# A change to a kernel

A Trainium2 kernel in Tile. Each change is traced through the code before it is run; then its result is given, and at the end why.

## The inputs

From the reference program:

~~~python
D_MODEL = 1024
BATCH = 1
SEQ = 1024
DEPTH = 2
D_MIX = D_MODEL
GROUP_W = D_MIX // 4
HEAD_DIM = 64
EPS = 1e-6
NEG_INF = -1e30
MLA_HEADS = GROUP_W // HEAD_DIM
MLA_NOPE = 64
MLA_ROPE = 32
MLA_V = GROUP_W // MLA_HEADS
MLA_Q_RANK = GROUP_W
MLA_KV_RANK = GROUP_W // 2
ROPE_THETA = 10000.0
Q_BLOCK = 128
S5_GROUP_CH = 16
S5_GROUPS = GROUP_W // S5_GROUP_CH
S5_STATE = 64
S5_DT_MIN = 1e-3
S5_DT_MAX = 1e-1
DIL_HEADS = GROUP_W // HEAD_DIM
DIL_PAIRS = ((128, 1), (512, 4), (2048, 16))
T5_BUCKETS = 32
T5_MAX_DIST = 2048
DN_HEADS = GROUP_W // HEAD_DIM
DN_DK = HEAD_DIM
DN_DV = HEAD_DIM
DN_CONV = 4
DN_CHUNK = 64
DN_DT_MIN = 1e-3
DN_DT_MAX = 1e-1
FFN_HIDDEN = -(-8 * D_MODEL // (3 * 256)) * 256
IN_SPLITS = (MLA_Q_RANK, MLA_KV_RANK, MLA_ROPE, GROUP_W, 3 * GROUP_W, 3 * GROUP_W, DN_HEADS, DN_HEADS, GROUP_W)
IN_COLS = MLA_Q_RANK + MLA_KV_RANK + MLA_ROPE + 8 * GROUP_W + 2 * DN_HEADS
kernel_name = 'hybrid_parallel_mixer_trunk'
~~~

The reference program's inputs, by name, type and shape:

~~~text
x: float32 [1, 1024, 1024]
attn_norm: float32 [2, 1024]
w_in: float32 [2, 1024, 2472]
w_out: float32 [2, 1024, 1024]
mla_q_norm: float32 [2, 256]
mla_kv_norm: float32 [2, 128]
mla_w_uq: float32 [2, 256, 384]
mla_w_ukv: float32 [2, 128, 512]
mla_qk_q: float32 [2, 96]
mla_qk_k: float32 [2, 96]
s5_lambda_re: float32 [2, 16, 64]
s5_lambda_im: float32 [2, 16, 64]
s5_log_dt: float32 [2, 16]
s5_b_re: float32 [2, 16, 64, 16]
s5_b_im: float32 [2, 16, 64, 16]
s5_c_re: float32 [2, 16, 16, 64]
s5_c_im: float32 [2, 16, 16, 64]
s5_d: float32 [2, 256]
s5_w_glu: float32 [2, 256, 512]
dil_q_norm: float32 [2, 64]
dil_k_norm: float32 [2, 64]
t5_bias: float32 [32, 4]
dn_conv: float32 [2, 4, 768]
dn_a_log: float32 [2, 4]
dn_dt_bias: float32 [2, 4]
dn_o_norm: float32 [2, 64]
ffn_norm: float32 [2, 1024]
ffn_w1: float32 [2, 1024, 2816]
ffn_w3: float32 [2, 1024, 2816]
ffn_w2: float32 [2, 2816, 1024]
~~~

## The kernel

This version passes the check below. Parts that the changes do not touch are left out, as marked.

~~~python
import math
from contextlib import ExitStack
import numpy as np
import concourse.bass as bass
from concourse import mybir
F32 = mybir.dt.float32
F32R = mybir.dt.float32r
I32 = mybir.dt.int32
BF16 = mybir.dt.bfloat16
AF = mybir.ActivationFunctionType
ALU = mybir.AluOpType
AX = mybir.AxisListType
PSUM = bass.MemoryType.PSUM
DRAM = bass.MemoryType.DRAM
P = 128
D = 1024
S = 1024
NT = S // P
KT = D // P
DEPTH = 2
HID = 2816
NHID = HID // P
IN_COLS = 2472
# ... lines 24 to 29 stand in the diff
    ("lvl2", 128), ("lvl4", 128), ("lvl8", 128), ("lvl16", 128),
    ("lvl1c", 32), ("eyec", 32), ("blk", 4), ("bones", 2), ("cos", 128), ("sin", 128),
# ... lines 32 to 38 left out
NZ = 1152
def _constants():
# ... lines 41 to 60 left out
    for nm, f in (("cos", np.cos), ("sin", np.sin)):
# ... lines 62 to 76 left out
    lnc = np.where(cnt > 0, np.log(np.maximum(cnt, 1)), NEG).astype(np.float32)
    lnc = np.broadcast_to(lnc, (4, NZ)).copy()
    flip = np.ascontiguousarray(np.eye(128, dtype=np.float32)[::-1])
    return cst, onehot, lnc, flip
class Trunk:
    def __init__(self, ctx, tc, a, dbg=None):
        self.tc, self.nc, self.a, self.dbg = tc, tc.nc, a, dbg
        nc = self.nc
        E = ctx.enter_context
        self.cp = E(tc.tile_pool(name="cp", bufs=1))
        self.sp = E(tc.tile_pool(name="sp", bufs=6))
# ... lines 88 to 95 stand in the diff
        self.dq = 0
        cst = self.cp.tile([P, NCST], F32, name="cst")
# ... lines 98 to 104 left out
    def nm(self, s):
        self.n += 1
        return f"{s}_{self.n}"
    def blk(self, s, shape=(P, 512), dt=F32):
        return self.bp.tile(list(shape), dt, tag="b", name=self.nm(s))
    def ablk(self, s, shape=(P, 512), dt=F32):
# ... lines 111 to 120 stand in the diff
        return self.rawp.tile(list(shape), F32, tag="r", name=self.nm(s))
    def small(self, w, s="s", tag=None, bufs=None, dt=F32):
        return self.sp.tile([P, w], dt, tag=tag or f"s{w}", name=self.nm(s), bufs=bufs)
    def ps(self, s="ps", k="x"):
        return self.pp[k].tile([P, 512], F32, tag=k, name=self.nm(s))
    def pb(self, s="pb"):
        return self.ps(s, "b")
    def dma(self, out, in_, eng=None):
        (eng or self.nc.sync).dma_start(out=out, in_=in_)
    def mm(self, out, l, r, st=True, sp=True):
        self.nc.tensor.matmul(out, l, r, start=st, stop=sp)
    def mm3(self, out, l, r, st, sp):
        self.mm(out, l[0], r[0], st, False)
        self.mm(out, l[0], r[1], False, False)
        self.mm(out, l[1], r[0], False, sp)
    def tr(self, out, in_):
        k = in_.shape[0]
        self.nc.tensor.transpose(out, in_, self.ident[:k, :k])
    def tt(self, out, x, y, op, eng=None):
        (eng or self.nc.vector).tensor_tensor(out, x, y, op)
    def mul(self, out, x, y, eng=None):
        self.tt(out, x, y, ALU.mult, eng)
    def add(self, out, x, y, eng=None):
        self.tt(out, x, y, ALU.add, eng)
    def sub(self, out, x, y, eng=None):
        self.tt(out, x, y, ALU.subtract, eng)
    def ts(self, out, x, s1, op0, s2=None, op1=None, eng=None):
        if op1 is None:
            (eng or self.nc.vector).tensor_scalar(out, x, s1, None, op0)
        else:
            (eng or self.nc.vector).tensor_scalar(out, x, s1, s2, op0, op1)
    def stt(self, out, x, s, y, op0, op1, eng=None):
        (eng or self.nc.vector).scalar_tensor_tensor(out, x, s, y, op0, op1)
    def act(self, out, in_, f=AF.Copy, **k):
        self.nc.scalar.activation(out, in_, f, **k)
# ... lines 156 to 158 left out
    def rsqrt(self, x, w, pool=False):
# ... lines 160 to 167 left out
        for _ in range(3):
# ... lines 169 to 182 left out
    def bc(self, x, mid, last):
        return x.unsqueeze(2).broadcast_to([x.shape[0], mid, last])
    def bcm(self, x, mid):
        return x.unsqueeze(1).broadcast_to([x.shape[0], mid, x.shape[1]])
    def row(self, ap, w, parts=P):
        return bass.AP(ap.tensor, ap.offset, [[0, parts], [1, w]])
    def dump(self, name, ap):
        if self.dbg is not None and name in self.dbg:
            self.dma(self.dbg[name], ap)
    def weights(self, src, s):
        shape = list(src.shape)
        r = self.raw(s, shape)
        self.dma(r, src)
        if len(shape) == 2:
            cut = [r[:, c:c + 512] for c in range(0, shape[1], 512)]
            per, w = 1, min(512, shape[1])
        else:
            w = shape[2]
            per = max(1, 512 // w)
            cut = [r[:, k:k + per, :] for k in range(0, shape[1], per)]
        out = []
        for x in cut:
            hi, lo = self.wblk(s + "h", x.shape, F32R), self.wblk(s + "l", x.shape, F32R)
            self.split(hi, lo, x)
            if len(shape) == 2:
                out.append((hi, lo))
            else:
# ... lines 210 to 217 stand in the diff
            self.act(n[c], src[c], AF.Square, accum_out=ss[:, c:c + 1])
        x = self.small(1, "x")
# ... lines 220 to 243 stand in the diff
        ws = []
        for k in range(0, KT, kk):
            ws += self.weights(w[:, k:k + kk, :], "wi")
            yield 0.01
        for t in range(NT):
            ps = self.pb("pr")
            for k in range(KT):
                self.mm3(ps[:, :n], self.stat(nT, t, k), ws[k], k == 0, k == KT - 1)
            done(t, ps[:, :n])
            yield 24 * n / 2400
    def proj_feat(self, l, nT, c0, done):
        w = self.a["w_in"][l][:, c0:c0 + P].rearrange("(k p) c -> p k c", p=P)
        ws = self.weights(w, "wf")
        for hf in range(2):
            ps = self.pb("pf")
            for k in range(KT):
# ... lines 260 to 286 stand in the diff
                    x0 = (7 - i) * P + c0
                    nc.vector.tensor_tensor_reduce(lg[c][:, :w], ps[:, :w], bias(h)[:, x0:x0 + w],
                                                   1.0, NEG, ALU.add, ALU.max, m[:, c:c + 1])
                pss.append((ps, w))
            nm = self.small(1, "nm")
# ... lines 292 to 296 left out
            for c, (ps, w) in enumerate(pss):
                src = ps[:, :w] if bias is None else lg[c][:, :w]
                acc = ls[i][:, e:e + 1] if nch == 1 else l2[:, c:c + 1]
                self.act(lg[c][:, :w], src, AF.Exp, accum_out=acc, bias=nm, scale=scale)
            if nch == 2:
# ... lines 302 to 316 stand in the diff
                    nc.vector.tensor_copy(pT[:, :w * P], ps[:, :w * P])
# ... lines 318 to 357 stand in the diff
        self.dma(tb[:32, :], a["t5_bias"])
# ... lines 359 to 384 stand in the diff
        for g, src in ((gq, self.a["dil_q_norm"]), (gk, self.a["dil_k_norm"])):
            for o in (0, 64):
# ... lines 387 to 441 stand in the diff
        self.dma(g[:, :256], self.row(a["mla_q_norm"][l], 256))
        self.dma(g[:, 256:], self.row(a["mla_kv_norm"][l], 128))
# ... lines 444 to 447 left out
        for n, src in enumerate((a["mla_qk_q"][l], a["mla_qk_k"][l])):
# ... lines 449 to 453 left out
            Sn = rt[:, 256:512].rearrange("p (t d) -> p t d", t=NT)
            cos = self.c["cos"].rearrange("p (t d) -> p t d", t=NT)
            sin = self.c["sin"].rearrange("p (t d) -> p t d", t=NT)
            self.mul(C[:, :, 0:16], cos, self.bcm(gr[:, 0:16], NT))
            self.mul(C[:, :, 16:32], cos, self.bcm(gr[:, 16:32], NT))
            self.mul(Sn[:, :, 0:16], sin, self.bcm(gr[:, 16:32], NT))
            self.ts(Sn[:, :, 0:16], Sn[:, :, 0:16], -1.0, ALU.mult)
# ... lines 461 to 474 stand in the diff
        self.mul(tmp[:, :, 0:16], x[:, :, 16:32], self.bcm(Sn[:, t, 0:16], H))
        self.mul(tmp[:, :, 16:32], x[:, :, 0:16], self.bcm(Sn[:, t, 16:32], H))
        self.mul(out, x, self.bcm(C[:, t, :], H))
        self.add(out, out, tmp)
    def mla_qkv(self, l):
        nc, a = self.nc, self.a
# ... lines 481 to 500 stand in the diff
            self.act(junk[:, 0:256], c[:, 0:256], AF.Square, accum_out=ss[:, 0:1])
            self.act(junk[:, 256:384], c[:, 256:384], AF.Square, accum_out=ss[:, 1:2])
            x = self.small(2, "mx")
# ... lines 504 to 508 left out
            pt = self.ps("mtr", "t")
            for k in range(3):
                self.tr(pt[:, k * P:(k + 1) * P], cn[:, k * P:(k + 1) * P])
# ... lines 512 to 522 stand in the diff
            s2, s3 = self.mblk("ms2"), self.mblk("ms3")
            self.act(s2[:, 0:384], pq[:, :384], AF.Square)
            self.act(s3[:, 0:256].rearrange("p (h d) -> p h d", h=4), kv[:, :, 0:64], AF.Square)
# ... lines 526 to 539 left out
            self.rope(t, 0, qn[:, :, 64:96], qr, tmp)
            self.act(qn[:, :, 64:96], qr)
# ... lines 542 to 568 stand in the diff
        kf = self.small(w, "ekf", tag=tag + "f", bufs=1)
# ... lines 570 to 629 left out
        def done(j):
            def f(hf, ps):
                x, y = self.mblk("cX"), self.blk("yT")
                X[j, hf] = x
                self.yT[j][hf] = y
                self.act(x, ps)
                self.act(y, x, scale=cw[:, 3, j:j + 1])
                for m in (1, 2, 3):
                    w = cw[:, 3 - m, j:j + 1]
                    self.stt(y[:, m:], x[:, :512 - m], w, y[:, m:], ALU.mult, ALU.add)
                    if hf:
                        self.stt(y[:, :m], X[j, 0][:, 512 - m:], w, y[:, :m], ALU.mult, ALU.add)
                self.act(y, y, AF.Silu)
            return f
# ... lines 644 to 651 left out
        on = self.small(64, "on", tag="on", bufs=1)
        self.dma(on, self.row(self.a["dn_o_norm"][l], 64))
        def done(t, ps):
            self.nc.vector.tensor_copy(self.ab[:, t, :], ps[:, 0:8])
            g = self.mblk("gate", (P, 256))
            self.act(g, ps[:, 8:264], AF.Silu)
            g3 = g.rearrange("p (h d) -> p h d", h=4)
            self.mul(g3, g3, self.bcm(on, 4), self.nc.gpsimd)
            self.dma(self.gD[t * P:(t + 1) * P, :], g)
# ... lines 661 to 670 left out
        sp = self.softplus(x, 32, "sp")
# ... lines 672 to 680 left out
        ps = self.ps("gs")
# ... lines 682 to 689 left out
        dS = self.small(16, "dS", tag="dS", bufs=1).rearrange("p (t c) -> p t c", t=NT)
        for o in range(2):
            nc.vector.tensor_copy(dS[o * 64:o * 64 + 64], dl[o * 64:o * 64 + 64, :, o::2])
        self.dS = dS
# ... lines 694 to 703 left out
        ss = self.small(64, "ssqk", tag="ssqk", bufs=1)
# ... lines 705 to 714 left out
    def dn_prep(self, t):
        nc = self.nc
        h4 = lambda x, d=None: x.rearrange("p (h d) -> p h d", h=4)
        kv = self.ps("kvt", "s")
# ... lines 719 to 726 left out
        Gm, E = self.ablk("Gm"), self.ablk("E")
# ... lines 728 to 739 left out
        hp = lambda h: slice((h % 2) * 64, (h % 2) * 64 + 64)
# ... lines 741 to 761 left out
        Tf, UU = Gm, self.ablk("UU")
# ... lines 763 to 794 left out
        for o in (0, 64):
            hi, lo = slice(o + 32, o + 64), slice(o, o + 32)
# ... lines 797 to 825 left out
        for h in range(4):
            self.mm(pw[hp(h), (h // 2) * P:(h // 2 + 1) * P], kbe[:, h * 64:(h + 1) * 64], U3[:, h, :])
# ... lines 828 to 834 stand in the diff
        c2 = lambda x: x.rearrange("p (c d) -> p c d", c=2)
        hs = lambda x, h: x[:, h * 64:(h + 1) * 64]
        Sh = lambda h: self.S[hp(h), (h // 2) * 64:(h // 2 + 1) * 64]
        if t:
            for e in range(2):
                pw = self.ps("ws")
# ... lines 841 to 845 left out
        pkv = self.ps("pkv")
        if t < NT - 1:
            for h in range(4):
                self.mm(pkv[hp(h), (h // 2) * 64:(h // 2 + 1) * 64], hs(kd, h), hs(vn, h))
        po = self.ps("po")
        for h in range(4):
            self.mm(hs(po, h), AT[:, h * P:(h + 1) * P], hs(vn, h))
        Z = self.mblk("oz", (P, 2, 256))
        z = Z[:, 0, :]
        if t:
            for e in range(2):
                p1 = self.ps("po1")
                for h in (e, e + 2):
                    self.mm(hs(p1, h // 2), self.dn_feat(h // 2, t)[hp(h)], Sh(h))
                self.mul(h4(z)[:, e::2, :], c2(p1[:, :128]), self.bc(self.eg[:, t, e::2], 2, 64))
            self.add(z, z, po[:, :256])
        else:
            nc.vector.tensor_copy(z, po[:, :256])
        if t < NT - 1:
            Sn = self.small(128, "S", tag="dnS", bufs=2)
            if t:
                s3 = Sn.rearrange("p (c d) -> p c d", c=2)
                self.mul(s3, self.S.rearrange("p (c d) -> p c d", c=2), self.bc(self.dS[:, t, :], 2, 64), nc.gpsimd)
                self.add(Sn, Sn, pkv[:, :128])
            else:
                nc.vector.tensor_copy(Sn, pkv[:, :128])
            self.S = Sn
        yield
        self.act(Z[:, 1, :], z, AF.Square)
        s4 = self.small(4, "os")
# ... lines 876 to 882 left out
        r = self.rsqrt(s4, 4, True)
        self.mul(r, r, rq)
        self.mul(h4(z), h4(z), self.bc(r, 4, 64))
# ... lines 886 to 892 stand in the diff
        self.dn_params(l)
        yield 1
        yield from self.dn_prep(0)
# ... lines 896 to 909 stand in the diff
        lr, li, ld = [self.small(n, "s5p", tag="s5" + k, bufs=1) for k in ("lr", "li", "ld")]
        for l in range(DEPTH):
            for o in range(2):
# ... lines 913 to 915 left out
                src = a["s5_log_dt"][l]
                self.dma(ld[d], bass.AP(src.tensor, src.offset + o, [[0, 64], [2, 8]]))
        T = lambda k: self.small(n, "s5t", tag="s5" + k, bufs=1)
# ... lines 919 to 979 left out
        for _ in range(2):
# ... lines 981 to 992 left out
    def s5_piece(self, l, q):
        nc, a = self.nc, self.a
        NG = 2
# ... lines 996 to 998 left out
        pr, pi = Pr[:, gs, :], Pi[:, gs, :]
# ... lines 1000 to 1003 left out
        for n, nm in enumerate(("s5_b_re", "s5_b_im")):
# ... lines 1005 to 1008 left out
        for n, nm in enumerate(("s5_c_re", "s5_c_im")):
# ... lines 1010 to 1080 left out
        px = self.ps("s5x", "s")
        for n in range(2):
            for g in range(4):
                o, gp = g % 2, g // 2
                hp = slice(o * 64, o * 64 + 64)
# ... lines 1086 to 1109 left out
        for o in range(2):
            py = self.ps("s5y", "s")
            hp = slice(o * 64, o * 64 + 64)
# ... lines 1113 to 1125 left out
        if q % 2:
            ys = []
            for th in range(2):
                yh, yl = self.ablk("s5yh", dt=F32R), self.ablk("s5yl", dt=F32R)
                pt = self.ps("s5t", "s")
                for t in range(4):
                    self.tr(pt[:, t * P:(t + 1) * P], self.s5k[th][:, t, :])
                self.act(yh, pt)
                self.sub(yl, pt, yh.bitcast(F32))
# ... lines 1135 to 1141 stand in the diff
        gw = self.weights(self.a["s5_w_glu"][l].rearrange("(k p) c -> p k c", p=P), "glu")
# ... lines 1143 to 1148 stand in the diff
                    for k in range(2):
# ... lines 1150 to 1168 stand in the diff
        def done(t, ps):
            u = self.mblk("u", (P, 256))
            self.act(u, ps)
# ... lines 1172 to 1180 stand in the diff
        for c in range(2):
            self.dma(h[c], src[:, c * 512:(c + 1) * 512])
        return h
# ... lines 1184 to 1209 stand in the diff
            for n, nm in enumerate(("ffn_w1", "ffn_w3")):
                w = a[nm][l][:, j * P:(j + 1) * P].rearrange("(k p) c -> p k c", p=P)
                ws = self.weights(w, nm)
# ... lines 1213 to 1241 left out
        for n, g in enumerate(groups):
            up(g[0])
            if n:
                down(groups[n - 1], ws, False)
            for j in g[1:]:
# ... lines 1247 to 1327 stand in the diff
        "dn_o_norm", "ffn_norm", "ffn_w1", "ffn_w3", "ffn_w2"]
def build(nc, arrays, tile_mod, dbg=None):
# ... lines 1330 to 1351 left out
~~~

## The check

Each version is built for the chip and then run in the instruction-level simulator with its race detector on. The run must end, and the outputs must be finite and agree with the reference within bounds. A version can fail by a data race, a semaphore race, a deadlock, NaN or inf, wrong values, a read of memory that it has not written, or a refusal by the build. The simulator fills memory that was never written with NaN and refuses most reads of bytes that still belong to an earlier tile. Tile gives a tile its slot at its first write; tiles of one tag take their slots in the order in which the code first writes them, while other ready work may be reordered; a deadlock over slots is found when the kernel is built.

## Change 1, to the kernel above

~~~diff
--- before.py
+++ after.py
@@ -24,6 +24,10 @@
 EPS = 1e-6
 NEG = -1e30
 FG = 3
+MP = 4
+R_B, PRIO_B, R_M, R_D, R_W, R_A = 1, 1000, 1, 1, 1, 1
+NORM_ENG = lambda nc: nc.gpsimd
+BP = 17
 C_MLA, C_U, C_DIL, C_DN, C_AB = 0, 416, 672, 1440, 2208
 _LAYOUT = [
     ("ident", 128), ("tri_le", 128), ("tri_gt", 128), ("ones", 128), ("neg", 128),
@@ -88,8 +92,9 @@
         self.rawp = E(tc.tile_pool(name="rawp", bufs=2))
         self.wp = E(tc.tile_pool(name="wp", bufs=18))
         self.ap = E(tc.tile_pool(name="ap", bufs=16))
-        self.mp = E(tc.tile_pool(name="mp", bufs=4))
-        self.bp = E(tc.tile_pool(name="bp", bufs=49))
+        self.mp = E(tc.tile_pool(name="mp", bufs=MP))
+        self.bp = E(tc.tile_pool(name="bp", bufs=BP))
+        self.gp = E(tc.tile_pool(name="gp", bufs=8))
         self.pp = {k: E(tc.tile_pool(name="ps" + k, bufs=2, space=PSUM)) for k in "bstx"}
         self.dp = E(tc.tile_pool(name="dp", bufs=1, space=DRAM))
         self.n = 0
@@ -111,10 +116,10 @@
         return self.ap.tile(list(shape), dt, tag="a", name=self.nm(s))
     def mblk(self, s, shape=(P, 512), dt=F32):
         return self.mp.tile(list(shape), dt, tag="m", name=self.nm(s))
+    def big(self, s, shape=(P, 4, 512), dt=F32):
+        return self.gp.tile(list(shape), dt, tag="g", name=self.nm(s))
     def halves(self, s, dt=F32):
         return [self.blk(s, dt=dt) for _ in range(2)]
-    def pairs(self, s):
-        return self.blk(s + "h", dt=F32R), self.blk(s + "l", dt=F32R)
     def wblk(self, s, shape=(P, 512), dt=F32):
         return self.wp.tile(list(shape), dt, tag="w", name=self.nm(s))
     def raw(self, s, shape=(P, 1024)):
@@ -210,8 +215,11 @@
                 out += [(hi[:, k, :], lo[:, k, :]) for k in range(x.shape[1])]
         return out
     def new_T(self, s):
-        return [[self.pairs(s) for _ in range(KT)] for _ in range(2)]
+        return [None, None]
     def norm_tile(self, t, src, gain, nT):
+        hf, o = t // 4, (t % 4) * P
+        if o == 0:
+            nT[hf] = [(self.big("nh", dt=F32R), self.big("nl", dt=F32R)) for _ in range(2)]
         ss = self.small(2, "ss")
         n = [self.mblk("n") for _ in range(2)]
         for c in range(2):
@@ -220,24 +228,23 @@
         self.ts(x, ss[:, 0:1], ss[:, 1:2], ALU.add, 1.0 / D, ALU.mult)
         self.ts(x, x, EPS, ALU.add)
         r = self.rsqrt(x, 1)
-        hf, o = t // 4, (t % 4) * P
         for c in range(2):
-            self.stt(n[c], src[c], r, gain[c], ALU.mult, ALU.mult)
+            self.ts(n[c], src[c], r, ALU.mult)
             ps = self.ps("ntr", "t")
             for k in range(4):
                 self.tr(ps[:, k * P:(k + 1) * P], n[c][:, k * P:(k + 1) * P])
-            for k in range(4):
-                hi, lo = nT[hf][4 * c + k]
-                p = ps[:, k * P:(k + 1) * P]
-                self.act(hi[:, o:o + P], p)
-                self.sub(lo[:, o:o + P], p, hi[:, o:o + P].bitcast(F32))
+            hi, lo = nT[hf][c]
+            v = n[c].rearrange("p (k t) -> p k t", k=4)
+            self.mul(v, ps.rearrange("p (k t) -> p k t", k=4), self.bc(gain[:, 4 * c:4 * c + 4], 4, P))
+            self.act(hi[:, :, o:o + P], v)
+            self.sub(lo[:, :, o:o + P], v, hi[:, :, o:o + P].bitcast(F32), NORM_ENG(self.nc))
     @staticmethod
     def stat(nT, t, k):
         o = (t % 4) * P
-        return [x[:, o:o + P] for x in nT[t // 4][k]]
+        return [x[:, k % 4, o:o + P] for x in nT[t // 4][k // 4]]
     @staticmethod
     def mov(nT, hf, k):
-        return nT[hf][k]
+        return [x[:, k % 4, :] for x in nT[hf][k // 4]]
     def proj_tok(self, l, nT, c0, n, done):
         w = self.a["w_in"][l][:, c0:c0 + n].rearrange("(k p) c -> p k c", p=P)
         kk = 4 if n <= 256 else 2
@@ -260,27 +267,28 @@
                 self.mm3(ps, ws[k], self.mov(nT, hf, k), k == 0, k == KT - 1)
             done(hf, ps)
             yield 5.2
-    def attention(self, pr, qk, v, bias, scale, out):
+    def attention(self, heads, qk, v, bias, scale, out, kS, kO):
         nc = self.nc
         ls, po = {}, {}
+        nh = len(heads)
         def logits(i, e):
-            h = 2 * pr + e
+            h = heads[e]
+            if e == 0:
+                ls[i] = self.small(nh, "ls", tag="ls")
+            qT, kT = qk(h)
             n = (i + 1) * P
-            if e == 0:
-                ls[i] = self.small(2, "ls", tag="ls")
-            qT, kT = qk(h)
             nch = (n + 511) // 512
             m = self.small(2, "m")
             pss = []
             lg = []
             for c in range(nch):
                 c0, w = c * 512, min(512, n - c * 512)
-                ps = self.ps("S", "s")
+                ps = self.ps("S", kS)
                 last = c == nch - 1 and bias is None
                 self.mm(ps[:, :w], qT[i // 4][:, (i % 4) * P:(i % 4 + 1) * P], kT[c][:, :w], True, not last)
                 if last:
                     self.mm(ps[:, w - P:w], self.identb, self.negb, False, True)
-                lg.append(self.ablk("lg"))
+                lg.append(self.lblk("lg", bias is None))
                 if bias is None:
                     nc.vector.tensor_reduce(m[:, c:c + 1], ps[:, :w], AX.X, ALU.max)
                 else:
@@ -302,15 +310,15 @@
                 self.add(ls[i][:, e:e + 1], l2[:, 0:1], l2[:, 1:2])
             return lg
         def values(i, e, lg):
-            h = 2 * pr + e
+            h = heads[e]
             if e == 0:
-                po[i] = self.ps("po", "x")
+                po[i] = self.ps("po", kO)
             for j0 in range(0, i + 1, 4):
                 ps = self.ps("pt", "t")
                 w = min(4, i + 1 - j0)
                 for j in range(w):
                     self.tr(ps[:, j * P:(j + 1) * P], lg[j0 // 4][:, j * P:(j + 1) * P])
-                pT = self.ablk("pT")
+                pT = self.lblk("pT", bias is None)
                 if (e + j0 // 4) % 2:
                     self.act(pT[:, :w * P], ps[:, :w * P])
                 else:
@@ -318,40 +326,49 @@
                 for j in range(w):
                     self.mm(po[i][:, e * 64:(e + 1) * 64], pT[:, j * P:(j + 1) * P], v(j0 + j, h),
                             j0 + j == 0, j0 + j == i)
-            if e == 1:
-                rl = self.small(2, "rl", tag="rl")
+            if e == nh - 1:
+                rl = self.small(nh, "rl", tag="rl")
                 nc.vector.reciprocal(rl, ls.pop(i))
-                y = self.mblk("y", (P, P))
-                self.mul(y.rearrange("p (h d) -> p h d", h=2),
-                         po.pop(i)[:, :P].rearrange("p (h d) -> p h d", h=2), self.bc(rl, 2, 64))
-                out(i, y)
-        steps = [(i, e) for i in range(NT) for e in range(2)]
+                y, then = out(i)
+                self.mul(y.rearrange("p (h d) -> p h d", h=nh),
+                         po.pop(i)[:, :nh * 64].rearrange("p (h d) -> p h d", h=nh), self.bc(rl, nh, 64))
+                then()
         live = []
-        for s in steps:
-            live.append((*s, logits(*s)))
-            if len(live) > 2:
-                values(*live.pop(0))
-            yield 0.44 * (s[0] + 1)
+        for i in range(NT):
+            for e in range(nh):
+                live.append((i, e, logits(i, e)))
+                if len(live) > 2:
+                    values(*live.pop(0))
+                yield 0.28 * (i + 1)
         for x in live:
             values(*x)
         yield 1
-    def to_mixed(self, mixed, k0):
-        def f(t, y):
-            nk = y.shape[1] // P
-            o = (t % 4) * P
-            ps = self.ps("mx", "t")
-            for k in range(nk):
-                self.tr(ps[:, k * P:(k + 1) * P], y[:, k * P:(k + 1) * P])
-            for k in range(nk):
-                hi, lo = mixed[k0 + k][t // 4]
-                p = ps[:, k * P:(k + 1) * P]
-                self.act(hi[:, o:o + P], p)
-                self.sub(lo[:, o:o + P], p, hi[:, o:o + P].bitcast(F32))
-        return f
-    def new_mixed(self, mixed, k, hf):
-        if mixed[k] is None:
-            mixed[k] = [None, None]
-        mixed[k][hf] = self.pairs("mx")
+    def lblk(self, s, late):
+        return self.ablk(s) if late else self.wblk(s)
+    def mix(self, n, sources):
+        hi, lo = self.mblk("mxh", dt=F32R), self.mblk("mxl", dt=F32R)
+        o = 0
+        for x in sources:
+            w = x.shape[1]
+            self.act(hi[:, o:o + w], x)
+            self.sub(lo[:, o:o + w], x, hi[:, o:o + w].bitcast(F32))
+            o += w
+        return hi, lo
+    def mix_early(self, t):
+        x = self.mblk("me")
+        self.dma(x[:, 0:256].rearrange("p (m c) -> p m c", m=2),
+                 self.sD[:, t * P:(t + 1) * P].rearrange("(m p) c -> p m c", p=P))
+        self.dma(x[:, 256:512], self.zD[t * P:(t + 1) * P, :])
+        ps = self.ps("mx", "t")
+        for k in range(2):
+            self.tr(ps[:, k * P:(k + 1) * P], x[:, 256 + k * P:256 + (k + 1) * P])
+        return self.mix(4, [x[:, 0:256], ps[:, 0:256]])
+    def mix_late(self, t):
+        y = self.ym.pop(t)
+        ps = self.ps("mx", "t")
+        for k in range(4):
+            self.tr(ps[:, k * P:(k + 1) * P], y[:, k * P:(k + 1) * P])
+        return self.mix(4, [ps])
     def dil_bias(self):
         nc, a = self.nc, self.a
         tb = self.small(4, "tb")
@@ -359,26 +376,26 @@
         F = self.dp.tile([4, NZ], F32, name="dilF")
         for c0, w in ((0, 512), (512, 512), (1024, NZ - 1024)):
             ps = self.ps("db")
-            oh = self.blk("oh", (32, 512))
+            oh = self.wblk("oh", (32, 512))
             self.dma(oh[:, :w], a["onehot"][:, c0:c0 + w])
             self.mm(ps[:4, :w], tb[:32, :], oh[:, :w])
-            ln = self.blk("lnc", (4, 512))
+            ln = self.wblk("lnc", (4, 512))
             self.dma(ln[:, :w], a["lnc"][:, c0:c0 + w])
             self.add(ln[:, :w], ln[:, :w], ps[:4, :w])
             self.dma(F[:, c0:c0 + w], ln[:, :w])
         self.dilT = self.dp.tile([4, P, 1024], F32, name="dilT")
-        flip = self.blk("flip", (P, P))
+        flip = self.wblk("flip", (P, P))
         self.dma(flip, a["flip"])
         for h in range(4):
             for c in range(2):
-                b = self.blk("Tb")
+                b = self.wblk("Tb")
                 self.dma(b, bass.AP(F.tensor, F.offset + h * NZ + c * 512, [[1, P], [1, 512]]))
                 ps = self.ps("Tp")
                 self.mm(ps, flip, b)
-                o = self.blk("Tf")
+                o = self.wblk("Tf")
                 nc.vector.tensor_copy(o, ps)
                 self.dma(self.dilT[h][:, c * 512:(c + 1) * 512], o)
-    def dil_tile(self, l):
+    def dil_mixer(self, l):
         nc = self.nc
         gq = self.small(1, "gq")
         gk = self.small(1, "gk")
@@ -387,55 +404,48 @@
                 self.dma(g[o:o + 64, :], src[l].rearrange("(p o) -> p o", o=1))
         gq8 = self.small(1, "gq8")
         self.ts(gq8, gq, 64 ** -0.5, ALU.mult)
-        self.dq_ = [[None, None] for _ in range(2)]
-        self.dk_ = [[None, None] for _ in range(2)]
-        if not hasattr(self, "vD"):
-            self.vD = self.dp.tile([S, 256], F32, name="vD")
-        def qk(t, ps):
+        dqk = [None, None]
+        dv = self.big("dv", (P, NT, 256))
+        self.dma(dv, self.pD[:, 928:1184].rearrange("(t p) c -> p t c", p=P))
+        for t in range(NT):
             hf, o = t // 4, (t % 4) * P
             if o == 0:
-                for k in range(2):
-                    self.dq_[k][hf] = self.blk("dqT")
-                    self.dk_[k][hf] = self.blk("dkT")
+                dqk[hf] = self.big("dqk")
+            x = self.mblk("dx")
+            self.dma(x, self.pD[t * P:(t + 1) * P, 416:928])
             sq = self.mblk("dsq")
-            self.act(sq, ps, AF.Square)
+            self.act(sq, x, AF.Square)
             ss = self.small(8, "dss")
             nc.vector.tensor_reduce(ss, sq.rearrange("p (h d) -> p h d", h=8), AX.X, ALU.add)
-            x = self.small(8, "dx")
-            self.ts(x, ss, 1.0 / 64, ALU.mult, EPS, ALU.add)
-            r = self.rsqrt(x, 8, True)
-            self.mul(sq.rearrange("p (h d) -> p h d", h=8), ps.rearrange("p (h d) -> p h d", h=8), self.bc(r, 8, 64))
+            e = self.small(8, "dx")
+            self.ts(e, ss, 1.0 / 64, ALU.mult, EPS, ALU.add)
+            r = self.rsqrt(e, 8, True)
+            self.mul(sq.rearrange("p (h d) -> p h d", h=8), x.rearrange("p (h d) -> p h d", h=8), self.bc(r, 8, 64),
+                     nc.gpsimd)
             pt = self.ps("dtr", "t")
             for k in range(4):
                 self.tr(pt[:, k * P:(k + 1) * P], sq[:, k * P:(k + 1) * P])
-            for k in range(2):
-                self.act(self.dq_[k][hf][:, o:o + P], pt[:, k * P:(k + 1) * P], scale=gq8)
-                self.ts(self.dk_[k][hf][:, o:o + P], pt[:, (2 + k) * P:(3 + k) * P], gk, ALU.mult)
-        def v(t, ps):
-            x = self.mblk("dvx", (P, 256))
-            self.act(x, ps)
-            self.dma(self.vD[t * P:(t + 1) * P, :], x)
-        return qk, v
-    def dil_attention(self, mixed):
-        self.dv_ = []
-        for n in range(4):
-            v = self.blk("dv", (P, 2, 256))
-            self.dma(v, self.vD[n * 256:(n + 1) * 256, :].rearrange("(t p) c -> p t c", p=P))
-            self.dv_.append(v)
+            p3 = pt.rearrange("p (k t) -> p k t", k=4)
+            self.act(dqk[hf][:, 0:2, o:o + P], p3[:, 0:2, :], scale=gq8)
+            self.ts(dqk[hf][:, 2:4, o:o + P], p3[:, 2:4, :], gk, ALU.mult)
+            yield 1.2
+        if not hasattr(self, "yD"):
+            self.yD = self.dp.tile([S, 256], F32, name="yD")
         for pr in range(2):
             T = []
             for h in range(2):
                 tl = self.raw("T")
                 self.dma(tl, self.dilT[2 * pr + h])
                 T.append(tl)
-            out = self.to_mixed(mixed, 4 + pr)
-            hp = lambda x, h: [y[(h % 2) * 64:(h % 2) * 64 + 64, :] for y in x]
-            for hf in range(2):
-                self.new_mixed(mixed, 4 + pr, hf)
+            hs = lambda h: slice((h % 2) * 64, (h % 2) * 64 + 64)
+            def out(i):
+                y = self.mblk("y", (P, P))
+                return y, lambda: self.dma(self.yD[i * P:(i + 1) * P, pr * P:(pr + 1) * P], y)
             yield from self.attention(
-                pr, lambda h: (hp(self.dq_[pr], h), hp(self.dk_[pr], h)),
-                lambda j, h: self.dv_[j // 2][:, j % 2, h * 64:(h + 1) * 64],
-                lambda h: T[h % 2], 1.0, out)
+                (2 * pr, 2 * pr + 1),
+                lambda h: ([x[hs(h), pr, :] for x in dqk], [x[hs(h), 2 + pr, :] for x in dqk]),
+                lambda j, h: dv[:, j, h * 64:(h + 1) * 64],
+                lambda h: T[h % 2], 1.0, out, "b", "x")
     def mla_consts(self, l):
         nc, a = self.nc, self.a
         g = self.blk("mg", (P, 384))
@@ -461,14 +471,6 @@
             self.mul(Sn[:, :, 16:32], sin, self.bcm(gr[:, 0:16], NT))
             rope.append((C, Sn))
         self.mla_col, self.mla_rope = col, rope
-    def mla_in(self):
-        if not hasattr(self, "cD"):
-            self.cD = self.dp.tile([S, 416], F32, name="cD")
-        def done(t, ps):
-            c = self.mblk("mc")
-            self.act(c[:, :416], ps)
-            self.dma(self.cD[t * P:(t + 1) * P, :], c[:, :416])
-        return done
     def rope(self, t, n, x, out, tmp):
         C, Sn = self.mla_rope[n]
         H = x.shape[1]
@@ -481,20 +483,17 @@
         self.mla_consts(l)
         uq = self.weights(a["mla_w_uq"][l].rearrange("(k p) c -> p k c", p=P), "uq")
         ukv = self.weights(a["mla_w_ukv"][l], "ukv")
-        self.mq_ = [[None, None] for _ in range(4)]
-        self.mk_ = [[None, None] for _ in range(4)]
-        self.mv_ = [None] * 4
-        yield
+        self.mq_ = [None, None]
+        self.mk_ = [None, None]
+        self.mv_ = self.big("mv", (P, NT, 256))
+        yield 0.1
         for t in range(NT):
             hf, o = t // 4, (t % 4) * P
             if o == 0:
-                for h in range(4):
-                    self.mq_[h][hf] = self.blk("mqT")
-                    self.mk_[h][hf] = self.blk("mkT")
-            if t % 2 == 0:
-                self.mv_[t // 2] = self.blk("mv", (P, 2, 256))
+                self.mq_[hf] = self.big("mqT")
+                self.mk_[hf] = self.big("mkT")
             c = self.mblk("mc")
-            self.dma(c[:, :416], self.cD[t * P:(t + 1) * P, :])
+            self.dma(c[:, :416], self.pD[t * P:(t + 1) * P, 0:416])
             junk = self.mblk("mj")
             cn = junk[:, 0:384]
             ss = self.small(2, "mss")
@@ -512,11 +511,11 @@
             ch, cl = self.wblk("mch", dt=F32R), self.wblk("mcl", dt=F32R)
             self.act(ch[:, :384], pt[:, :384])
             self.sub(cl[:, :384], pt[:, :384], ch[:, :384].bitcast(F32))
-            pq = self.ps("mq")
+            pq = self.ps("mq", "b")
             for k in range(2):
                 self.mm3(pq[:, :384], (ch[:, k * P:(k + 1) * P], cl[:, k * P:(k + 1) * P]),
                          uq[k], k == 0, k == 1)
-            pkv = self.ps("mkv")
+            pkv = self.ps("mkv", "b")
             self.mm3(pkv, (ch[:, 256:384], cl[:, 256:384]), ukv[0], True, True)
             kv = pkv.rearrange("p (h d) -> p h d", h=4)
             q3 = pq[:, :384].rearrange("p (h d) -> p h d", h=4)
@@ -542,27 +541,30 @@
             kr = junk[:, 384:416].unsqueeze(1)
             self.rope(t, 1, c[:, 384:416].unsqueeze(1), kr, junk[:, 416:448].unsqueeze(1))
             self.mul(kn[:, :, 64:96], kr.broadcast_to([P, 4, 32]), self.bc(r8[:, 4:8], 4, 32))
-            self.act(self.mv_[t // 2][:, t % 2, :].rearrange("p (h d) -> p h d", h=4), kv[:, :, 64:128])
+            self.act(self.mv_[:, t, :].rearrange("p (h d) -> p h d", h=4), kv[:, :, 64:128])
             for n, (src, dst) in enumerate(((qn, self.mq_), (kn, self.mk_))):
                 pt = self.ps("mqt", "t")
                 for h in range(4):
                     self.tr(pt[:96, h * P:(h + 1) * P], src[:, h, :])
-                for h in range(4):
-                    d = dst[h][hf][:96, o:o + P]
-                    if h % 2:
-                        self.act(d, pt[:96, h * P:(h + 1) * P], scale=self.mla_col[:96, n:n + 1])
-                    else:
-                        self.ts(d, pt[:96, h * P:(h + 1) * P], self.mla_col[:96, n:n + 1], ALU.mult)
-            yield 3
-    def mla_attention(self, mixed, pr):
-        hp = lambda x: [y[:96, :] for y in x]
-        out = self.to_mixed(mixed, pr)
-        for hf in range(2):
-            self.new_mixed(mixed, pr, hf)
+                d = dst[hf][:96, :, o:o + P]
+                p3 = pt[:96, :].rearrange("p (h t) -> p h t", h=4)
+                if n:
+                    self.act(d, p3, scale=self.mla_col[:96, n:n + 1])
+                else:
+                    self.ts(d, p3, self.mla_col[:96, n:n + 1], ALU.mult)
+            yield 5.2
+    def mla_attention(self):
+        hp = lambda x, h: [y[:96, h, :] for y in x]
+        def out(i):
+            y = self.mblk("ym")
+            self.dma(y[:, 256:512], self.yD[i * P:(i + 1) * P, :])
+            def then():
+                self.ym[i] = y
+            return y[:, 0:256], then
         yield from self.attention(
-            pr, lambda h: (hp(self.mq_[h]), hp(self.mk_[h])),
-            lambda j, h: self.mv_[j // 2][:, j % 2, h * 64:(h + 1) * 64],
-            None, 96 ** -0.5, out)
+            range(4), lambda h: (hp(self.mq_, h), hp(self.mk_, h)),
+            lambda j, h: self.mv_[:, j, h * 64:(h + 1) * 64],
+            None, 96 ** -0.5, out, "s", "x")
     def expa(self, x, w, tag):
         v, p = self.small(w, "ev", tag=tag + "v", bufs=1), self.small(w, "ep", tag=tag + "p", bufs=1)
         k = self.small(w, "ek", tag=tag + "k", bufs=1, dt=I32)
@@ -828,7 +830,7 @@
         self.act(wT, pw[:, :256])
         self.chunk[t] = (kd, AT, wT, u, vn, hp, hk)
         yield
-    def dn_seq(self, t, mixed):
+    def dn_seq(self, t):
         nc = self.nc
         kd, AT, wT, u, vn, hp, hk = self.chunk.pop(t)
         h4 = lambda x: x.rearrange("p (h d) -> p h d", h=4)
@@ -886,7 +888,7 @@
         self.mul(z, z, gt)
         self.dma(self.zD[t * P:(t + 1) * P, :], z)
         yield
-    def dn_mixer(self, l, mixed):
+    def dn_mixer(self, l):
         self.chunk = {}
         if not hasattr(self, "zD"):
             self.zD = self.dp.tile([S, 256], F32, name="zD")
@@ -896,14 +898,7 @@
         for t in range(NT):
             if t + 1 < NT:
                 yield from self.dn_prep(t + 1)
-            yield from self.dn_seq(t, mixed)
-    def dn_out(self, mixed, t):
-        if t % 4 == 0:
-            for k in (6, 7):
-                self.new_mixed(mixed, k, t // 4)
-        z = self.mblk("zt", (P, 256))
-        self.dma(z, self.zD[t * P:(t + 1) * P, :])
-        self.to_mixed(mixed, 6)(t, z)
+            yield from self.dn_seq(t)
     def s5_params(self):
         nc, a = self.nc, self.a
         n = DEPTH * 8
@@ -1135,7 +1130,7 @@
                 ys.append((yh, yl))
             self.s5y.append(ys)
             yield 1
-    def s5_mixer(self, l, mixed):
+    def s5_mixer(self, l):
         self.s5y = []
         for q in range(4):
             yield from self.s5_piece(l, q)
@@ -1143,6 +1138,7 @@
         if not hasattr(self, "sD"):
             self.sD = self.dp.tile([256, S], F32, name="sD")
         for m in range(2):
+            y = [self.ablk("sy") for _ in range(2)]
             for q in range(2):
                 pv, pg = self.ps("gv", "s"), self.ps("gg", "s")
                 for ps, c0 in ((pg, 256 + m * P), (pv, m * P)):
@@ -1150,19 +1146,12 @@
                         self.mm3(ps, [x[:, c0:c0 + P] for x in gw[k]], self.s5y[k][q], k == 0, k == 1)
                 sg = self.ablk("sg")
                 self.act(sg, pg, AF.Sigmoid)
-                self.mul(sg, pv, sg)
-                self.dma(self.sD[m * P:(m + 1) * P, q * 512:(q + 1) * 512], sg)
+                for hf in range(2):
+                    v = lambda x: x.rearrange("p (t k) -> p t k", t=4)[:, :, hf * 64:(hf + 1) * 64]
+                    self.mul(y[hf].rearrange("p (k t) -> p t k", t=8)[:, 4 * q:4 * q + 4, :], v(pv), v(sg))
                 yield 3
-    def s5_out(self, mixed, hf):
-        for m in range(2):
-            self.new_mixed(mixed, 2 + m, hf)
-            hi, lo = mixed[2 + m][hf]
-            sg = self.mblk("sg")
-            src = sg.rearrange("p (t k) -> p t k", t=8)
-            self.dma(src, self.sD[m * P:(m + 1) * P, :].rearrange("p (t k) -> p t k", t=8)[:, :, hf * 64:(hf + 1) * 64])
-            v = lambda x: x.rearrange("p (k t) -> p t k", t=8)
-            self.act(v(hi), src)
-            self.sub(v(lo), src, v(hi).bitcast(F32))
+            for hf in range(2):
+                self.dma(self.sD[m * P:(m + 1) * P, hf * 512:(hf + 1) * 512], y[hf])
     def s5_in(self):
         if not hasattr(self, "uD"):
             self.uD = self.dp.tile([S, 256], F32, name="uD")
@@ -1172,9 +1161,8 @@
             self.dma(self.uD[t * P:(t + 1) * P, :], u)
         return done
     def gain(self, src):
-        g = self.halves("gain")
-        for c in range(2):
-            self.dma(g[c], self.row(src[c * 512:(c + 1) * 512], 512))
+        g = self.small(8, "gain", tag="gain", bufs=2)
+        self.dma(g, src.rearrange("(k p) -> p k", p=P))
         return g
     def load_rows(self, src, s):
         h = self.halves(s)
@@ -1184,26 +1172,32 @@
     def store_rows(self, dst, h):
         for c in range(2):
             self.dma(dst[:, c * 512:(c + 1) * 512], h[c])
-    def w_out(self, l, mixed, ks, t_pre=None, t_done=None):
-        ws = {k: self.weights(self.a["w_out"][l][k * P:(k + 1) * P, :], "wo") for k in ks}
+    def w_out(self, l, ks, t_mixed, t_pre=None, t_done=None):
+        while not self.has(t_mixed, 0):
+            yield "wait"
+        ws = [self.weights(self.a["w_out"][l][k * P:(k + 1) * P, :], "wo") for k in ks]
         yield 0.1
         for t in range(NT):
             if t_pre:
                 t_pre(t)
-            h, o = self.h[t], (t % 4) * P
+            h = self.h[t]
+            while not self.has(t_mixed, t):
+                yield "wait"
+            hi, lo = t_mixed(t)
             for c in range(2):
-                s = slice(c * 512, (c + 1) * 512)
                 ps = self.pb("wo")
-                for n, k in enumerate(ks):
-                    self.mm3(ps, [x[:, o:o + P] for x in mixed[k][t // 4]], ws[k][c],
-                             n == 0, n == len(ks) - 1)
+                for n in range(len(ks)):
+                    s = slice(n * P, (n + 1) * P)
+                    self.mm3(ps, (hi[:, s], lo[:, s]), ws[n][c], n == 0, n == len(ks) - 1)
                 self.add(h[c], h[c], ps)
             if t_done:
                 t_done(t)
             yield 5.2
+    def has(self, f, t):
+        return f != self.mix_late or t in self.ym
     def ffn(self, l, nT, done):
         a = self.a
-        groups = [list(range(g, min(g + FG, NHID))) for g in range(0, NHID, FG)]
+        groups = [[0]] + [list(range(g, g + FG)) for g in range(1, NHID, FG)]
         gT = {}
         def up(j):
             pss = {}
@@ -1247,81 +1241,98 @@
                 up(j)
             ws = w2(g)
         down(groups[-1], ws, True)
-    def proj_1(self, l, nT):
+    def keep(self, o):
+        def done(t, ps):
+            w = ps.shape[1]
+            x = self.mblk("px")
+            self.act(x[:, :w], ps)
+            self.dma(self.pD[t * P:(t + 1) * P, o:o + w], x[:, :w])
+        return done
+    def projections(self, l, nT):
         yield from self.proj_tok(l, nT, C_U, 256, self.s5_in())
+        self.got.add("u")
         cv = self.dn_conv(l)
         for j in range(6):
             yield from self.proj_feat(l, nT, C_DN + j * P, cv(j))
         yield from self.proj_tok(l, nT, C_AB, 264, self.dn_abgate(l))
-    def proj_2(self, l, nT):
-        yield from self.proj_tok(l, nT, C_MLA, 416, self.mla_in())
-        qk, v = self.dil_tile(l)
-        yield from self.proj_tok(l, nT, C_DIL + 512, 256, v)
-        yield from self.proj_tok(l, nT, C_DIL, 512, qk)
+        self.got.add("dn")
+        yield from self.proj_tok(l, nT, C_MLA, 416, self.keep(0))
+        yield from self.proj_tok(l, nT, C_DIL + 512, 256, self.keep(928))
+        yield from self.proj_tok(l, nT, C_DIL, 512, self.keep(416))
+        self.got.add("all")
     @staticmethod
     def go(gen):
         for _ in gen:
             pass
-    @staticmethod
-    def weave(*streams):
-        st = [[g, float(a), float(b)] for g, a, b in streams]
+    def after(self, what, gen, then=None):
+        while what not in self.got:
+            yield "wait"
+        yield from gen
+        if then:
+            self.got.add(then)
+    def weave(self, *streams):
+        st = [[float(a), n, float(b), c, g] for n, (g, a, b, c) in enumerate(streams)]
+        now = 0.0
         while st:
-            x = min(st, key=lambda v: v[1] / v[2])
-            try:
-                c = next(x[0])
-                x[1] += 1.0 if c is None else c
-            except StopIteration:
-                st.remove(x)
-    @staticmethod
-    def chain(*gens):
+            st.sort(key=lambda v: v[:2])
+            waits = 0
+            for x in st:
+                with ExitStack() as e:
+                    if x[3]:
+                        e.enter_context(self.tc.high_priority(offset=x[3]))
+                    c = next(x[4], "end")
+                if c == "wait":
+                    continue
+                if c == "end":
+                    st.remove(x)
+                else:
+                    now = max(now, x[0])
+                    x[0] = max(x[0], now) + (1.0 if c is None else c) / x[2]
+                break
+            else:
+                raise RuntimeError(f"every stream waits: {self.got} {st}")
+    def chain(self, *gens):
         for g in gens:
             yield from g
     def run(self):
         nc, a = self.nc, self.a
-        self.dil_bias()
-        self.s5_params()
         hD = self.dp.tile([S, D], F32, name="hD")
+        self.pD = self.dp.tile([S, 1184], F32, name="pD")
         nT = self.new_T("n0")
         g = self.gain(a["attn_norm"][0])
         for t in range(NT):
             self.norm_tile(t, self.load_rows(a["x"][0, t * P:(t + 1) * P, :], "x"), g, nT)
+        self.s5_params()
+        self.dil_bias()
         for l in range(DEPTH):
-            mixed = [None] * KT
             self.h = [None] * NT
-            self.weave((self.proj_1(l, nT), 0, 105), (self.s5_mixer(l, mixed), 20, 60))
+            self.got, self.ym = set(), {}
             src = (lambda t: a["x"][0, t * P:(t + 1) * P, :]) if l == 0 else (lambda t: hD[t * P:(t + 1) * P, :])
             def pre(t):
                 self.h[t] = self.load_rows(src(t), "h")
-                if t % 4 == 0:
-                    self.s5_out(mixed, t // 4)
-                self.dn_out(mixed, t)
-            att = self.chain(self.dil_attention(mixed), self.mla_attention(mixed, 0), self.mla_attention(mixed, 1))
-            self.weave((self.proj_2(l, nT), 0, 96), (self.dn_mixer(l, mixed), 0, 60))
-            self.weave((self.dil_attention(mixed), 0, 70), (self.w_out(l, mixed, (2, 3, 6, 7), pre), 0, 42))
-            self.go(self.mla_qkv(l))
-            self.go(self.mla_attention(mixed, 0))
-            self.go(self.mla_attention(mixed, 1))
-            st = {}
+            nT2 = self.new_T("n2")
+            gn = self.gain(a["ffn_norm"][l])
             def post(t):
-                if t == 0:
-                    st["nT"] = self.new_T("n2")
-                    st["g"] = self.gain(a["ffn_norm"][l])
-                self.norm_tile(t, self.h[t], st["g"], st["nT"])
-            self.go(self.w_out(l, mixed, (4, 5, 0, 1), None, post))
-            nT2 = st["nT"]
+                self.norm_tile(t, self.h[t], gn, nT2)
+            self.weave(
+                (self.projections(l, nT), 0, 1, 0),
+                (self.after("u", self.chain(self.s5_mixer(l), self.after("dn", self.dn_mixer(l), "zd"))), 20, R_B, PRIO_B),
+                (self.after("all", self.mla_qkv(l), "mla"), 200, R_M, 0),
+                (self.after("all", self.dil_mixer(l), "dil"), 200, R_D, 0),
+                (self.after("zd", self.w_out(l, (2, 3, 6, 7), self.mix_early, pre), "wo"), 200, R_W, 0),
+                (self.after("dil", self.after("mla", self.mla_attention())), 200, R_A, 0),
+                (self.after("wo", self.w_out(l, (0, 1, 4, 5), self.mix_late, None, post)), 200, 1, 0))
             st = {}
             if l + 1 < DEPTH:
+                gn = self.gain(a["attn_norm"][l + 1])
+                nT = self.new_T("n0")
                 def done(t):
-                    if t == 0:
-                        st["nT"] = self.new_T("n0")
-                        st["g"] = self.gain(a["attn_norm"][l + 1])
-                    self.norm_tile(t, self.h[t], st["g"], st["nT"])
+                    self.norm_tile(t, self.h[t], gn, nT)
                     self.store_rows(hD[t * P:(t + 1) * P, :], self.h[t])
             else:
                 def done(t):
                     self.store_rows(a["out"][0, t * P:(t + 1) * P, :], self.h[t])
             self.ffn(l, nT2, done)
-            nT = st.get("nT")
 _INS = ["x", "attn_norm", "w_in", "w_out", "mla_q_norm", "mla_kv_norm", "mla_w_uq", "mla_w_ukv", "mla_qk_q",
         "mla_qk_k", "s5_lambda_re", "s5_lambda_im", "s5_log_dt", "s5_b_re", "s5_b_im", "s5_c_re", "s5_c_im",
         "s5_d", "s5_w_glu", "dil_q_norm", "dil_k_norm", "t5_bias", "dn_conv", "dn_a_log", "dn_dt_bias",
~~~

### Trace

**Step 1. The hunks in order.**
- Constants: `MP = 4`, `BP = 17`, four-slot `m`, all rates 1, `PRIO_B` 1000, `NORM_ENG` gives gpsimd.
- Pools: `bp` 49 to 17, new `gp` with 8 slots of [P,4,512]; `wp` stays 18, `ap` 16, PSUM tags b, s, t, x two banks each.
- `big` added, `pairs` removed.
- `norm_tile`/`stat`/`mov`: normed activations in four `g` tiles per half; the gain becomes [P,8], per-feature after the transpose.
- `attention`: list of heads, PSUM tags `kS`, `kO`, `lblk` choosing tag `w` or `a`, `out(i)` returning a tile and a closure.
- `to_mixed`/`new_mixed` replaced by `mix`, `mix_early`, `mix_late`.
- `dil_bias`: scratch moved from tag b to tag w.
- `dil_mixer`: reads `pD`, holds `dv`, two `dqk`; writes `yD`.
- MLA: `mq_`, `mk_` two `g` tiles each, `mv_` one.
- `dn_*`, `s5_*`: `mixed` removed; `sD` now stored already permuted by halves.
- `w_out`: waits on `t_mixed`; `ffn` groups [0], then sevens of three.
- `keep`, `projections`, `after`, new `weave`, `run`: seven streams in one weave.

**Step 2. Space.** Formerly `bp` took 49 × 2 = 98 KiB. Now 17 × 2 + 8 × 8 = 98 KiB. The rest are small tiles of a few bytes per partition. The total is nearly unchanged, so the space question closes.

**Step 3. Operands of `norm_tile`.** `self.mul(v, ps..., self.bc(gain...))` runs on VectorE with one PSUM input, which is legal. `self.sub(lo..., v, hi..., NORM_ENG)` runs on GpSimd, and v, hi and lo are all SBUF. Gain index `4*c+k` on partition p matches feature `(k p)`. For c=1, k=2, p=5 it is feature 6·128+5, and `stat` for k=6 reads `nT[..][1][:, 2]`. It agrees. In `dil_mixer` the gpsimd mul takes `x`, which is SBUF.

**Step 4. Column maps.** `pD` holds MLA at 0:416, q/k at 416:928, v at 928:1184, and the readers use the same ranges. The late mix gives MLA columns then `yD`, with ks (0,1,4,5). The early mix gives `sD` rows (k 2,3) then z (6,7). They agree. `sD` half hf is written at columns hf·512 + k·8 + t', as the old `s5_out` permutation did; `mix_early` then takes t·128 slices. The blocks match. `ffn`: 1 + 7·3 = 22 = NHID.

**Step 5. Names read through DRAM.** `yD` is written by `dil_mixer` and read in MLA's `out` only after "dil". `zD` and `sD` are read only after "zd". The traced order puts writes first, so dependencies exist.

**Step 6. `g` slots.** nT fills 8. Then `dv`, `dqk`×2, `mv`, `mq`×2, `mk`×2 also make 8. `nT2` needs four at t=0: three come from the dilated mixer, and the fourth is `mq_[0]`, free after MLA's i=3 logits. At t=4 it needs four more: `mq_[1]`, `mk_[0]`, `mk_[1]` after logits(7,3), `mv_` after values(7,3). Does any tag tie these together? That depends on when the late `w_out` is traced, so the weave clock comes first.

**Step 7. The clock.** Projection costs: 20.5 + 62.4 + 21 + 33 + 20.5 + 41, about 199. "dn" comes near 104, "all" near 200. The B stream starts at 20. Its yields are mostly in lines left out; the removed `weave` call gave s5 `20, 60` and dn `0, 60`, which suggests about 60 each. On that reading s5 ends by about 80, dn runs from 104 to about 165, and "zd" is set before 200. The unseen yields could push it later.

**Step 8. `w` slots with that clock.** At 200 the M stream traces `uq`: [P,2,384], per=1, two cuts, 4 tiles; `ukv`: one cut, 2 tiles. Six are live until the last `qkv` tile. M yields 0.1. D takes its step at 200, then W at 200 calls `weights` for four ks, [128,1024] each, two cuts, hi and lo: 16 tiles. 6 + 16 = 22 against 18. Four W tiles find no slot. Next M's tile 0 at 200.1 writes `ch, cl = self.wblk("mch"...)`, later in the same tag. They cannot be first written before W's last four, those wait for `uq` to be released, and `uq` waits for the matmuls that read `ch`. That is a cycle.

**Step 9. If W starts later.** Between 200 and about 237 the same cycle forms at any `qkv` tile. Between then and about 252 `dil_mixer` still uses tag w through `lblk(..., False)`. Sixteen W tiles leave 2, while three `logits` are traced before the first `values`: 3 to 6 `lg` tiles. The `mx` tiles of W follow `pt` of the blocked values in tag t, so W cannot finish to free them. This jams too. Only "zd" after about 252 avoids it. The choice of tag a for the later MLA attention and w for the dilated one hints that dn was meant to outlast the dilated mixer, so this is not excluded.

**Step 10. Tag m, if L overlaps A.** With W done by A's start, A's `ym(i)` come at relative clocks 1.7, 4.2, 7.8, 12.6, 18.5, 25.5, 33.6; L runs t=4 at 22.6, t=5 at 27.8, t=6 at 33.6. `norm_tile(4)` and `(5)` hold all four m slots, since `self.act(hi..., v)` has no g slot. `ym(6)` then gets none, and its `mx` tile precedes `pt` of values(7,0) in tag t. The small `m` tile of logits(7,2) follows `ss` of `norm_tile(6)` in tag s2, and the Square that first writes `ss` also needs an m slot, so logits(7,2) keep both banks of tag s and logits(7,3) cannot release `mk_`. This is a second cycle. With W finishing after A it vanishes.

**Step 11. Tag b.** `h` takes 16 of 17. MLA constants in tag b are partly in unseen lines; if two remain, h(7) waits for `qkv` to end, and M's tile 7 is traced before it. This does not close a loop by itself.

**Step 12. Weighing.** Indices, operands and space hold. The weakest place is slot demand in one weave: tag w with 22 wanted of 18, met first, and tag m with g second. Both depend on dn's unseen yields, for which the old weights point to the bad side. The forecast is a deadlock over slots found at the build, with real room for a pass if dn runs long.

Verdict before the run: it deadlocks (chance of passing: 40 in 100).

### Result

The version deadlocked.

~~~text
DeadlockException: Deadlock detected!
Tile gain_2801_14154 (needed by I-14155, InstDMACopy from kernel.py::134) is waiting for a slot of tag 'gain' of pool 'sp' (bufs=2); all of that tag's slots are held by gain_161_759, gain_2050_9360.
Tile h_1490_7480 (needed by I-7482, InstDMACopy from kernel.py::134) is waiting for a slot of tag 'b' of pool 'bp' (bufs=17); all of that tag's slots are held by h_1049_5893, h_1050_5894, h_1119_6171, h_1120_6172, h_1202_6442, h_1203_6443, h_1268_6686, h_1269_6687, h_1334_6938, h_1335_6939, h_1398_7193, h_1399_7194, h_993_5622, h_994_5623, mg_925_5399, rope_928_5407, rope_930_5416.
Tile woh_968_5514 (needed by I-5516, InstActivation from kernel.py::160) is waiting for a slot of tag 'w' of pool 'wp' (bufs=18); all of that tag's slots are held by ukvh_937_5434, ukvl_938_5435, uqh_932_5424, uqh_934_5428, uql_933_5425, uql_935_5429, woh_953_5484, woh_955_5488, woh_958_5494, woh_960_5498, woh_963_5504, woh_965_5508, wol_954_5485, wol_956_5489, wol_959_5495, wol_961_5499, wol_964_5505, wol_966_5509.
Tile T_1079_6036 (needed by I-6037, InstDMACopy from kernel.py::134) is waiting for a slot of tag 'r' of pool 'rawp' (bufs=2); all of that tag's slots are held by T_1078_6034, wo_967_5512.
If the tiles on a line above must be live at the same time, raise bufs= for their tag or give some of them another tag.
  line 1360, in kernel: build(nc, arrays, _tile)
  line 1348, in build: with tile_mod.TileContext(nc) as tc, ExitStack() as ctx:
~~~

## Trying a fix

Step 8 found this fault: woh_968 waits for tag 'w', whose 18 slots hold six uq/ukv tiles and twelve wo tiles. Steps 9 and 10 supply the repair's limits: W must follow M and D, A must follow W, and in this patch `norm_tile` leaves L.

~~~diff
--- before.py
+++ after.py
@@ -1320,7 +1320,9 @@
                 (self.after("all", self.mla_qkv(l), "mla"), 200, R_M, 0),
                 (self.after("all", self.dil_mixer(l), "dil"), 200, R_D, 0),
-                (self.after("zd", self.w_out(l, (2, 3, 6, 7), self.mix_early, pre), "wo"), 200, R_W, 0),
-                (self.after("dil", self.after("mla", self.mla_attention())), 200, R_A, 0),
-                (self.after("wo", self.w_out(l, (0, 1, 4, 5), self.mix_late, None, post)), 200, 1, 0))
+                (self.after("zd", self.after("dil", self.after("mla", self.w_out(l, (2, 3, 6, 7), self.mix_early, pre))), "wo"), 200, R_W, 0),
+                (self.after("wo", self.mla_attention()), 200, R_A, 0),
+                (self.after("wo", self.w_out(l, (0, 1, 4, 5), self.mix_late)), 200, 1, 0))
+            for t in range(NT):
+                post(t)
             st = {}
             if l + 1 < DEPTH:
~~~

In trace order tag w now peaks at 16 for W or L, and about 15 for M beside D. Tag b holds 16 `h` tiles after the three MLA tiles end. L takes each `ym` soon after A makes it, so four m slots suffice, and `nT2` takes its eight g slots after the MLA tiles die. Left-out lines, especially in `ffn`, could still hide a demand; a pass is likely. Chance of passing: 80 in 100.

The patched version passed the check.

The run confirms that the patched version builds and passes; it was not run on a chip. The patch cures the fault but gives up W beside M and D, A beside W, and `norm_tile` within L. No run tested deferring `post` alone. "W must follow M and D" is too strong: a separate tag for W's weights would also keep the two demands apart, if SBUF has the space. "A must follow W" is not a limit of tag `w`, and step 10 does not supply it, since its last sentence allows the opposite order. It rests on tag `m`: L frees the eight `ym` tiles only after W, and they cannot all wait in four slots that each `mix_early` also needs for `me`, `mxh` and `mxl`. More slots for `ym` would loosen it. This last mend was not run.

## Why change 1 failed

Tiles of one tag are first written in code order, so a stream in a `weave` that still has to write a tile before it can free its others waits behind every earlier request for that tag. The rule comes from the stated check. Before the change, `self.go(self.mla_qkv(l))` ran alone, with both `w_out` calls outside it, so the two demands on tag `w` did not meet.

On a chip. The build stops while the instructions are being ordered, so no program exists and nothing reaches a chip.

The trace in hindsight. The forecast reached the real cause; step 8 decided it. The last sentence of step 10 is false. If W finished after A, `mix_late`, which frees the `ym` tiles, would be traced only after all eight of them, and tag `m` has four slots, so `ym(4)` would wait behind tiles that cannot be freed. The escape in step 9 and the room for a pass in step 12 rest on that case and fall with it.

Step 7 rested on left-out yields and a guess from old weights. The tile numbers, `woh_953` soon after `ukvl_938`, settle that the early `w_out` started beside `qkv`, so step 9's hint of a long dn did not apply. Step 11's condition is met, with three constants (`mg` and two `rope`) in tag `b`.

Step 10's second cycle, `ym` in tag `m` against `norm_tile`, was not shown by a run: the patched version takes `norm_tile` out of L, so it does not test that cycle.

To carry over. When sequential phases become interleaved streams, add up per tag the tiles each stream holds for its whole life. Then check whether the stream that must free them still has to allocate from the same tag behind another stream's request.
